# Hybrid sparse-attention transformer block with gated branch merge and feed-forward

A Trainium2 kernel in raw Bass, and a series of changes to it. Each change is traced through the code, then its result is given.

The kernel runs one transformer block on one core: input projections, attention branches, a gated merge, the output projection with residual, and a normalised feed-forward; the widths give `HT` = 4, `NT` = `KT` = 8 and `O_STEPS` = 16. Weights pass through a `Ring`: the sync engine loads an item into one of 2 `raw` slots, the scalar engine's `split_hi` copies it to one of 4 `hi` slots, Pool's `split_lo` subtracts to get `lo`, and the tensor engine multiplies with both parts. In the `O_STEPS` loops the tensor engine fills `psA`, the vector engine adds the residual into `hrow`, and the scalar engine squares the finished rows. Late in those loops `normed` scales a row tile into `hn`, `turn_h` transposes it into two `psT` banks, `turned_h` copies them to `hTh` and `h_lo` writes the remainder to `hTl`. Order between engines, and outside the tensor engine between two accesses of one engine to the same bytes, rests on counting semaphores such as `hn_done`, `ht_ps`, `hh_done`, `hl_done` and `h_done`.

## The inputs

The reference program's inputs, by name, type and shape:

~~~text
x: float32 [1, 1024, 1024]
norm_mix: float32 [1, 1024]
w_in: float32 [1, 1024, 4316]
cmp_pos_k: float32 [1, 32, 64]
cmp_w1_k: float32 [1, 2048, 256]
cmp_w2_k: float32 [1, 256, 64]
cmp_pos_v: float32 [1, 32, 64]
cmp_w1_v: float32 [1, 2048, 256]
cmp_w2_v: float32 [1, 256, 64]
w_branch_nsa: float32 [1, 512, 1024]
w_branch_dsa: float32 [1, 512, 1024]
w_out: float32 [1, 1024, 1024]
norm_ffn: float32 [1, 1024]
w_gate: float32 [1, 1024, 2816]
w_up: float32 [1, 1024, 2816]
w_down: float32 [1, 2816, 1024]
norm_final: float32 [1024]
~~~

## The kernel

This version passes the check below. Parts that the changes do not touch are left out, as marked.

~~~python
from contextlib import ExitStack
import concourse.bass as bass
import numpy as np
from concourse import mybir
F32 = mybir.dt.float32
F32R = mybir.dt.float32r
BF16 = mybir.dt.bfloat16
I32 = mybir.dt.int32
ALU = mybir.AluOpType
ACT = mybir.ActivationFunctionType
X = mybir.AxisListType.X
P = 128
HD = 64
NEG = -1e30
BIG = 1e4
EPS = 1e-6
def nth(keys):
    return {k: n + 1 for n, k in enumerate(keys)}
def hybrid_block(nc, A, out, scratch):
    _, S, D = A["x"].shape
    FF = A["w_gate"].shape[2]
    NT, KT, FT = S // P, D // P, FF // P
    HALF, HT = S // 2, S // 2 // P
    H, KV, G = 8, 2, 4
    IH = 4
    TOPK = 256
    WIN = 512
    SLC, NSLC, TOPN = 64, S // 64, 8
    CSTR, CBLK = 16, 32
    NW = (S - CBLK) // CSTR + 1
    JP = CBLK // 2
    HH = A["cmp_w1_k"].shape[2] // P
    off = np.cumsum([0, 512, 128, 128, 128, 128, 128, 128, 24, 512, 64, 64, 256, 64, 4]).tolist()
    (_, o_kc, _, _, _, o_kwn, _, _, o_qb, o_kb, _, _, _, _, o_gm) = off
    IDX, QB, CMP, WKV, QA = "idx", "qb", "cmp", "win", "qa"
    ORDER = [IDX, QB, CMP, WKV, QA]
    COLS = {IDX: (o_kb, o_gm - o_kb), QB: (o_qb, 512), CMP: (o_kc, 512), WKV: (o_kwn, 280), QA: (0, 512)}
    ROPED = {IDX: [(0, 1), (128, 5)], QB: [(0, 8)], CMP: [(0, 2), (256, 2)], WKV: [(0, 2)], QA: [(0, 8)]}
    QBLK = {IDX: [(128, 4, 2)], QB: [(0, 8, 0)], CMP: [], WKV: [], QA: [(0, 8, 0)]}
    KBLK = {IDX: [(0, 0), (384, 6)], QB: [], CMP: [(256, 0), (320, 2)], WKV: [(0, 0), (64, 2)], QA: []}
    GROUPS = {IDX: [4, 4], QB: [4, 4], CMP: [4, 2], WKV: [4], QA: [4, 4]}
# ... lines 42 to 45 left out
    def sem(name):
        return ctx.enter_context(nc.semaphore(name))
    def sb(stack, name, shape, dt=F32):
        return stack.enter_context(nc.sbuf_tensor(name, shape, dt))
# ... lines 50 to 61 left out
    TK = list(range(TOPK // P, NT))
# ... lines 63 to 72 left out
    def score_of(i):
        return score[:, sc_at[i]:sc_at[i] + P * (i + 1)]
# ... lines 75 to 77 left out
    RAW, RING = 2, 4
    def ring_memory(stack, tag):
        return ([sb(stack, f"{tag}_raw{n}", [P, 1024]) for n in range(RAW)],
                [sb(stack, f"{tag}_hi{n}", [P, 1024], F32R) for n in range(RING)],
                [sb(stack, f"{tag}_lo{n}", [P, 1024], F32R) for n in range(RING)])
    raw1, hi1, lo1 = ring_memory(one, "w1")
    zs = [sb(one, f"z{n}", [P, 512]) for n in range(2)]
# ... lines 85 to 90 left out
    with ExitStack() as s:
        XR = 4
# ... lines 93 to 124 left out
    PR = 3
# ... lines 126 to 174 left out
    psA = ctx.enter_context(nc.psum_tensor("psA", [P, 4, 512], F32))
    psT = ctx.enter_context(nc.psum_tensor("psT", [P, 4, 512], F32))
    psA2, psT2 = (ps[:].rearrange("p (a b) c -> p a (b c)", a=2) for ps in (psA, psT))
    TURN_AT = [12, 13, 14, 14]
    OUT_AT = 6
    def chunk_items(src, first, width):
        return [[(src[:, 2 * n:2 * n + 2, first:first + width], 0, 2, width)] for n in range(KT // 2)]
    items1 = sum((chunk_items(w_in, *COLS[c]) for c in ORDER), [])
    NCH = len(items1)
# ... lines 184 to 198 left out
    Z_STEPS, G_STEPS = 8 * len(ORDER), 4 * KT
    free1 = [8 * (n // 4) + 7 if n < NCH else Z_STEPS + 2 * (n - NCH) + 1 for n in range(len(items1))]
    M_STEPS, O_STEPS, F_STEPS = 2 * KT, 2 * NT, FT
    free2 = [2 * j + 1 for j in range(KT)] + [M_STEPS + 8 * (n // 4) + 7 for n in range(8)]
    for t in range(2):
        at = M_STEPS + O_STEPS + 2 * F_STEPS * t
        free2 += [at + n // 2 for n in range(2 * FT)] + [at + FT + n for n in range(FT)]
    class Ring:
        def __init__(self, tag, items, free, raw, hi, lo):
            self.items, self.free, self.raw, self.hi, self.lo = items, free, raw, hi, lo
            self.gone = []
            self.raw_in = [sem(f"{tag}_raw_in{n}") for n in range(RAW)]
            self.hi_done, self.lo_done, self.freed = sem(f"{tag}_hi"), sem(f"{tag}_lo"), sem(f"{tag}_free")
            self.landed, total = [], [0] * RAW
            for n, parts in enumerate(items):
                total[n % RAW] += 16 * len(parts)
                self.landed.append(total[n % RAW])
        def due(self, step, depth):
            return [n for n in range(depth, len(self.items)) if self.free[n - depth] == step]
        def used(self, n):
            parts = self.items[n]
            return parts[-1][1] + parts[-1][2] * parts[-1][3]
        def load(self, sp, n):
            if n >= RAW:
                sp.wait_ge(self.lo_done, n - RAW + 1)
            for src, at, k, w in self.items[n]:
                dst = self.raw[n % RAW][:, at:at + k * w].rearrange("p (k w) -> p k w", k=k)
                sp.dma_start(dst, src).then_inc(self.raw_in[n % RAW], 16)
        def split_hi(self, act, n):
            act.wait_ge(self.raw_in[n % RAW], self.landed[n])
            if n >= RING:
                act.wait_ge(*self.gone[n - RING])
            u = self.used(n)
            nc.scalar.copy(self.hi[n % RING][:, 0:u], self.raw[n % RAW][:, 0:u]).then_inc(self.hi_done, 1)
        def split_lo(self, pool, n):
            pool.wait_ge(self.hi_done, n + 1)
            u = self.used(n)
            nc.gpsimd.tensor_tensor(self.lo[n % RING][:, 0:u], self.raw[n % RAW][:, 0:u],
                                    self.hi[n % RING][:, 0:u].bitcast(F32), ALU.subtract).then_inc(self.lo_done, 1)
        def parts(self, n, k):
            return tuple(x[n % RING][:, 0:self.used(n)].rearrange("p (k w) -> p k w", k=k)
                         for x in (self.hi, self.lo))
    w1 = Ring("w1", items1, free1, raw1, hi1, lo1)
# ... lines 242 to 246 left out
    NA = 2 * NT
    LAST = len(zsteps) - 1
# ... lines 249 to 252 left out
    NU = len(units)
    units += [("dsa", i, h) for i in range(NT) for h in range(H)]
    BR = {"slc": 0, "win": 1, "dsa": 2}
    def keys_of(a, i):
        n = min(i + 1, WIN // P + 1) if a == "win" else i + 1
        return i + 1 - n, n
    def seg(n):
        return [(c, min(c + 512, n * P)) for c in range(0, n * P, 512)]
    E_LAG, T_LAG, V_LAG, F_LAG, Y_LAG = 1, 2, 3, 4, 6
    STEPS6 = len(units) + Y_LAG + 2
    C_BIAS, C_MAX, C_EXP, C_SUM, C_RECIP, C_TURN, C_RANK, C_OUT = 1, 2, 4, 5, 6, 8, 8, 9
    def at(u):
        return units[u] if 0 <= u < len(units) else (None, None, None)
    def cmp_tile(u, stage):
        for i in range(NT):
            if u - stage == (16 * i - 6 if i else 0):
                return i
        return None
    def y_of(u):
        a, i, h = at(u - Y_LAG)
        return (a, i) if a in ("slc", "dsa") and h == H - 1 else None
# ... lines 274 to 288 left out
    def by_act(key):
        return key[0] == "cp" or (key[0] == "p" and (key[1] + key[2]) % 2 == 0)
# ... lines 291 to 348 left out
    def tok(i):
        return slice(P * i, P * (i + 1))
    def heads(ap, n):
        return ap.rearrange("p (h d) -> p h d", h=n)
    N_CONST1 = 9
    N_CONST6 = N_CONST1 + 1 + 11
    def windows(eng, n, done):
        for g in range(KV):
            src = kcvcT[HD * g:HD * (g + 1), n, :].rearrange("p (c s) -> p s c", s=CSTR)
            for u in range(2):
                for j in range(2):
                    last = eng.tensor_tensor(
                        xc[n][HD * u:HD * (u + 1), 8 * j:8 * j + 8, g, 0:NW], src[:, u::2, j:j + NW],
                        posc[n][HD * g:HD * (g + 1), CSTR * j + u:CSTR * (j + 1):2].unsqueeze(2).to_broadcast([HD, 8, NW]),
                        ALU.add)
                    last.then_inc(done, 1)
    def evac_p(eng, copy, v, act_side):
        a, i, h = at(v)
        for g, (c0, c1) in enumerate(seg(keys_of(a, i)[1])):
            key = ("p", v, g)
            if by_act(key) != act_side:
                continue
            eng.wait_ge(t_ps, g6[key] + 1)
            if v >= 2:
                eng.wait_ge(pv_ps, v - 1)
            copy(pT[v % 2][:, c0 // P:c1 // P, :].rearrange("p k t -> p (k t)"), psT[:, g6[key] % 2, 0:c1 - c0])\
                .then_inc(t_act if act_side else t_dve, 1)
    @block.sync
    def _(sp):
        def load_x(i):
            if i >= XR:
                sp.wait_ge(xs_done, i - XR + 1)
            sp.dma_start(xr[i % XR][:], x_rows[i]).then_inc(x_in[i % XR], 16)
# ... lines 382 to 388 left out
        for i in range(XR, NT):
            load_x(i)
        for n in range(RAW, RAW + RING):
            w1.load(sp, n)
        def spill(q):
# ... lines 394 to 404 left out
        for q in range(Z_STEPS + 3):
            if q < Z_STEPS:
                for n in w1.due(q, RAW + RING):
                    w1.load(sp, n)
            if q >= 3:
                spill(q - 3)
        for g in range(G_STEPS):
            for n in w1.due(Z_STEPS + g, RAW + RING):
                w1.load(sp, n)
            sp.wait_ge(g_out, g + 1)
            sp.dma_start(gD[g // 2, :, HALF * (g % 2):HALF * (g % 2 + 1)], gst[g % 2][:])\
                .then_inc(g_stored[g % 2], 16)
        sp.wait_ge(g_ps, G_STEPS)
        sp.wait_ge(w1.lo_done, len(items1))
        sp.wait_ge(bl_done, Z_STEPS)
        sp.wait_ge(zt_ps, len(turned))
# ... lines 421 to 442 left out
        sp.wait_ge(t_dve, len(dve_took))
        for n in range(RAW + RING):
            w2.load(sp, n)
        sp.dma_start(gain2[:], A["norm_ffn"][0:1, :].to_broadcast([P, D])).then_inc(gain_in, 16)
        for m in range(M_STEPS):
            for n in w2.due(m - 2, RAW + RING):
                w2.load(sp, n)
            if m >= 2:
                sp.wait_ge(m_done, m - 1)
            j, half = m // 2, m % 2
            for b in range(2):
                sp.dma_start(gl[m % 2][:, b, :], gD[KT * b + j, :, HALF * half:HALF * (half + 1)])\
                    .then_inc(gl_in[m % 2], 16)
        sp.wait_ge(m_done, M_STEPS)
        for o in range(O_STEPS + 2):
            for n in w2.due(M_STEPS + o - 2, RAW + RING):
                w2.load(sp, n)
            if o >= O_STEPS:
                continue
            if o >= 2:
# ... lines 463 to 465 left out
        def store(i):
            sp.wait_ge(out_ready, i + 1)
            sp.dma_start(out_rows[i], hrow[:, i, :]).then_inc(stored, 16)
        for t in range(2):
            at_ = M_STEPS + O_STEPS + 2 * FT * t
            for f in range(FT):
                for n in w2.due(at_ + f, RAW + RING):
                    w2.load(sp, n)
                if t == 1 and OUT_AT <= f - 1 < OUT_AT + HT:
                    store(f - 1 - OUT_AT)
            for a in range(FT):
                for n in w2.due(at_ + FT + a, RAW + RING):
                    w2.load(sp, n)
                if t == 0 and a == FT // 2 - 1:
# ... lines 480 to 488 left out
        def made(ins):
            ins.then_inc(consts, 1)
            total[0] += 1
            pool.wait_ge(consts, total[0])
        def select(ap, keep, fill, first, per_row, pattern):
            made(pool.affine_select(out=ap, in_=ap, compare_op=keep, fill=fill, base=first,
                                    pattern=pattern, channel_multiplier=per_row))
# ... lines 496 to 524 left out
        def then(ins):
            ins.then_inc(pool_seq, 1)
            seq[0] += 1
            pool.wait_ge(pool_seq, seq[0])
        def block_scores(i):
            head = c_p[:].rearrange("p (a g) w -> p g a w", a=KV)
            then(nc.gpsimd.tensor_tensor(pg[:, :, 1:65], head[:, 0], head[:, 1], ALU.add))
            for g in range(2, G):
                then(nc.gpsimd.tensor_tensor(pg[:, :, 1:65], pg[:, :, 1:65], head[:, g], ALU.add))
            then(nc.gpsimd.tensor_tensor(bs[:], pg[:, :, 0:64:4], pg[:, :, 1:65:4], ALU.add))
            for k in (2, 3, 4):
                then(nc.gpsimd.tensor_tensor(bs[:], bs[:], pg[:, :, k:k + 64:4], ALU.add))
            then(nc.gpsimd.tensor_tensor(bs[:], bs[:], free_blk[:, i, :].unsqueeze(1).to_broadcast([P, KV, NSLC]), ALU.mult))
            nc.gpsimd.tensor_tensor(bs[:], bs[:], set_blk[:, i, :].unsqueeze(1).to_broadcast([P, KV, NSLC]), ALU.add)\
                .then_inc(bs_done, 1)
        def block_bias(i):
            n, w = 2 * (i + 1), P * (i + 1)
            pool.wait_ge(rank_done, i - TOPN // 2 + 1)
            pool.wait_ge(s_done, 16 * i)
            for a in range(KV):
                last = nc.gpsimd.tensor_copy(slcb[:, a, 0:w].rearrange("p (j s) -> p j s", s=SLC),
                                      rk[:, a, 0:n].unsqueeze(2).to_broadcast([P, n, SLC]))
            then(last)
            for a in range(KV):
                last = nc.gpsimd.tensor_tensor(slcb[:, a, w - P:w], slcb[:, a, w - P:w], causal[:, S - P:S], ALU.add)
            last.then_inc(sb_done, 1)
# ... lines 551 to 577 left out
    def _(act):
        a_ = nc.scalar
        for b in range(2):
# ... lines 581 to 593 left out
            for n in (2 * b, 2 * b + 1):
                w1.split_hi(act, n)
        def z_evac(q):
            c, i = zsteps[q]
# ... lines 598 to 655 left out
        def stage2(first, stop):
            for q in range(first, stop + 2):
                if q < stop:
                    for n in w1.due(q, RING):
                        w1.split_hi(act, n)
                    z_evac(q)
                if first <= q - 1 < stop:
                    block_hi(q - 1)
                if first <= q - 2 < stop:
                    turned_out(q - 2)
# ... lines 666 to 672 left out
        for g in range(G_STEPS):
            for n in w1.due(Z_STEPS + g, RING):
                w1.split_hi(act, n)
            act.wait_ge(g_ps, g + 1)
            if g >= 2:
# ... lines 678 to 691 left out
        for u in range(STEPS6):
# ... lines 693 to 703 left out
            v = u - E_LAG
            a, i, h = at(v)
            if a:
                n = P * keys_of(a, i)[1]
                act.wait_ge(s_done, v + 1)
                if v >= PR:
                    b, j, _ = at(v - PR)
                    act.wait_ge(t_ps, g6["p", v - PR, len(seg(keys_of(b, j)[1])) - 1] + 1)
                a_.activation(p_sb[v % PR][:, 0:n], s_sb[v % 2][:, 0:n], ACT.Exp, scale=-1.0,
                              bias=nmax[:, BR[a], i, h:h + 1],
                              accum_out=psum_p[:, BR[a], i, h:h + 1]).then_inc(p_done, 1)
            v = u - T_LAG
            if at(v)[0]:
                evac_p(act, a_.copy, v, True)
            i = cmp_tile(u, C_EXP)
            if i is not None:
                act.wait_ge(cs_out, i + 1)
                if i > TOPN // 2:
                    act.wait_ge(bs_done, i - TOPN // 2)
                a_.activation(c_p[:], c_s[:], ACT.Exp, scale=HD ** -0.5).then_inc(ce_done, 1)
        for n in range(RING):
            w2.split_hi(act, n)
        for m in range(M_STEPS):
            for n in w2.due(m, RING):
                w2.split_hi(act, n)
            act.wait_ge(m_done, m + 1)
            j, half = m // 2, m % 2
            a_.copy(mTh[:, j, HALF * half:HALF * (half + 1)], mf[m % 2][:]).then_inc(mh_done, 1)
        def squared(r, i, scratch):
            if r == 0 and i >= 1:
                act.wait_ge(hq_done, i)
            a_.activation(scratch, hrow[:, i, :], ACT.Square, accum_out=hstat[:, r, 0, i:i + 1]).then_inc(hq_done, 1)
        def root(r, c, n):
            act.wait_ge(hv_done, n)
            a_.activation(hstat[:, r, 2, c], hstat[:, r, 1, c], ACT.Sqrt).then_inc(hd_done, 1)
        def turned_h(i):
            b = i % HT
            for g in range(2):
                n = 2 * i + g
                act.wait_ge(ht_ps, n + 1)
                if n == 8:
                    act.wait_ge(f_ps, FT)
                a_.copy(hTh[:, 4 * g:4 * g + 4, tok(b)], psT[:, n % 4, :].rearrange("p (k t) -> p k t", k=4))\
                    .then_inc(hh_done, 1)
        def act_hi(fc):
            act.wait_ge(af_done, fc + 1)
            if fc >= FT:
                act.wait_ge(d_ps, 8)
            a_.copy(aTh[:, fc % FT, :], af[fc % 2][:]).then_inc(ah_done, 1)
        for o in range(O_STEPS):
            for n in (w2.due(M_STEPS + o - 1, RING) if o else []):
                w2.split_hi(act, n)
            for b in range(HT):
                if o == TURN_AT[b] + 1:
                    turned_h(b)
            if o == O_STEPS - 1:
                for n in w2.due(M_STEPS + o, RING):
                    w2.split_hi(act, n)
            if o >= NT:
                act.wait_ge(h_done, o + 1)
                squared(0, o - NT, squares[:])
            if o == O_STEPS - HT - 1:
                root(0, slice(0, HT), 1)
        root(0, slice(HT, NT), 2)
        for t in range(2):
            step = M_STEPS + O_STEPS + 2 * FT * t
            for f in range(FT):
                fc = FT * t + f
                for n in w2.due(step + f, RING):
                    w2.split_hi(act, n)
                act.wait_ge(f_ps, fc + 1)
                if fc >= 2:
                    act.wait_ge(af_done, fc - 1)
                if f < 2:
                    act.wait_ge(ht_ps, 2 * HT * (t + 1))
                a_.activation(sg[fc % 2][:], psA[:, 2 * (fc % 2), :], ACT.Silu).then_inc(sg_done, 1)
                if f >= 1:
                    act_hi(fc - 1)
                if t == 1 and f < HT:
                    if f == 0:
                        act.wait_ge(d_done, 8)
                    squared(1, f, psT2[:, f % 2, :])
                if t == 1 and f == OUT_AT - 1:
                    root(1, slice(0, HT), 3)
            act_hi(FT * t + FT - 1)
            for a in range(FT):
                for n in w2.due(step + FT + a, RING):
                    w2.split_hi(act, n)
                if t == 0 and a % 2 and a // 2 < HT:
                    turned_h(HT + a // 2)
        for b in range(HT):
            act.wait_ge(d_done, 12 + b + 1)
            if b >= 2:
                act.wait_ge(hq_done, NT + HT + b - 1)
            squared(1, HT + b, psA2[:, b % 2, :])
            root(1, slice(HT + b, HT + b + 1), 4 + b)
    @block.tensor
    def _(pe):
        def three(ps, pairs, start=True, stop=True):
            for n, ((ah, al), (bh, bl)) in enumerate(pairs):
                first, last = start and n == 0, stop and n == len(pairs) - 1
                pe.matmul(ps, ah, bh, start=first, stop=False)
                pe.matmul(ps, ah, bl, start=False, stop=False)
                mm = pe.matmul(ps, al, bh, start=False, stop=last)
            return mm
        def turn4(bank, blocks):
            for n, src in enumerate(blocks):
                mm = pe.transpose(bank[:, P * n:P * (n + 1)], src, ident[:])
            return mm
        pe.wait_ge(consts, 2)
        for n in range(NA):
            i, g = n // 2, n % 2
            pe.wait_ge(xs_done, i + 1)
            if n >= 4:
                pe.wait_ge(xl_done, n - 3)
            turn4(psT[:, n % 4, :], [xs[i % 2][:, P * k:P * (k + 1)] for k in range(4 * g, 4 * g + 4)]).then_inc(xt_ps, 1)
        def z_step(q):
            c, i = zsteps[q]
            width = COLS[c][1]
            if q >= 4:
                pe.wait_ge(z_out, q - 3)
            if q == NT:
                pe.wait_ge(sc_done, len(iunits))
            if q == 0:
                pe.wait_ge(xl_done, NA)
            for a in range(KT // 2):
                n = 4 * (q // NT) + a
                if i == 0:
                    pe.wait_ge(w1.lo_done, n + 1)
                hi, lo = w1.parts(n, 2)
                mm = three(psA[:, q % 4, 0:width],
                           [((xTh[:, 2 * a + k, tok(i)], xTl[:, 2 * a + k, tok(i)]), (hi[:, k, :], lo[:, k, :]))
                            for k in range(2)], a == 0, a == KT // 2 - 1)
# ... lines 837 to 850 left out
        def stage2(first, stop):
            for q in range(first, stop + 2):
                if q < stop:
                    z_step(q)
                if first <= q - 2 < stop:
                    z_turn(q - 2)
        def scores(ps, q_, k_hi, k_lo, n):
            for c0, c1 in seg(n):
                pe.matmul(ps[:, c0:c1], q_, k_hi[:, c0:c1], start=True, stop=False)
                mm = pe.matmul(ps[:, c0:c1], q_, k_lo[:, c0:c1], start=False, stop=True)
            return mm
# ... lines 862 to 869 left out
        for g in range(G_STEPS):
            n, half = NCH + g // 2, slice(HALF * (g % 2), HALF * (g % 2 + 1))
            pe.wait_ge(w1.lo_done, n + 1)
            if g < 4:
                pe.wait_ge(z_out, Z_STEPS - 3 + g)
# ... lines 875 to 901 left out
        def group(key):
            n = g6[key]
            if n >= 2:
                before = groups6[n - 2]
                pe.wait_ge(*((t_act, act_took[before]) if by_act(before) else (t_dve, dve_took[before])))
            return psT[:, n % 2, :]
        def accumulator(key):
            n = o6[key]
            if n >= 2:
                pe.wait_ge(o_out, o_took[opened[n - 2]])
            return psT[:, 2 + n % 2, :]
# ... lines 913 to 957 left out
                    ps, q_ = bank[:, HD * h:HD * (h + 1)], qt[i % 2][:, h, :]
                    pe.matmul(ps, q_, kcm[:, h // G, 0, :], start=True, stop=False)
                    mm = pe.matmul(ps, q_, kcm[:, h // G, 1, :], start=False, stop=True)
                mm.then_inc(t_ps, 1)
            i = cmp_tile(u, C_TURN)
            if i is not None:
                pe.wait_ge(cp_done, i + 1)
                turn4(group(("cp", i, 0)), [c_p[:, 2 * n:2 * n + 2, :].rearrange("p a w -> p (a w)") for n in range(4)])\
                    .then_inc(t_ps, 1)
            i = cmp_tile(u, C_OUT)
            if i is not None:
                pe.wait_ge(t_act, act_took["cp", i, 0])
                bank = group(("co", i, 0))
                for n in range(4):
                    mm = pe.matmul(bank[:, P * n:P * (n + 1)], c_pT[:, n, :], vbd[:, 2 * n // G, :], start=True, stop=True)
                mm.then_inc(t_ps, 1)
            if y_of(u):
                a, i = y_of(u)
                pe.wait_ge(*((y_done, 2 * i + 2) if a == "slc" else (o_out, o_took[a, i])))
                y = ya[(ysteps["y", a, i] - 1) % 2]
                turn4(group(("y", a, i)), [y[:, P * k:P * (k + 1)] for k in range(4)]).then_inc(t_ps, 1)
        pe.wait_ge(t_dve, len(dve_took))
        pe.wait_ge(s_done, len(units))
        for m in range(M_STEPS):
            j, half = m // 2, slice(HALF * (m % 2), HALF * (m % 2 + 1))
            pe.wait_ge(w2.lo_done, j + 1)
            if m >= 2:
                pe.wait_ge(m_done, m - 1)
            hi, lo = w2.parts(j, KT)
            for b, set_ in enumerate(("nsa", "dsa")):
                mm = three(psA[:, 2 * (m % 2) + b, :],
                           [((hi[:, 4 * b + k, :], lo[:, 4 * b + k, :]), (yTh[set_][:, k, half], yTl[set_][:, k, half]))
                            for k in range(4)])
            mm.then_inc(m_ps, 1)
        def turn_h(i):
            pe.wait_ge(hn_done, i + 1)
            for g in range(2):
                n = 2 * i + g
                if n >= 4:
                    pe.wait_ge(hl_done, n - 3)
                turn4(psT[:, n % 4, :], [hn[i % 2][:, P * k:P * (k + 1)] for k in range(4 * g, 4 * g + 4)])\
                    .then_inc(ht_ps, 1)
        for o in range(O_STEPS):
            n, i = o // NT, o % NT
            if o >= 4:
                pe.wait_ge(h_done, o - 3)
            else:
                pe.wait_ge(m_done, M_STEPS - 1 + o // 2)
            for a in range(KT // 2):
                item = KT + 4 * n + a
                if o == 0:
                    pe.wait_ge(ml_done, 4 * a + 3)
                elif o == HT:
                    pe.wait_ge(ml_done, M_STEPS)
                if i == 0:
                    pe.wait_ge(w2.lo_done, item + 1)
                hi, lo = w2.parts(item, 2)
                mm = three(psA[:, o % 4, :], [((mTh[:, 2 * a + k, tok(i)], mTl[:, 2 * a + k, tok(i)]), (hi[:, k, :], lo[:, k, :]))
                                              for k in range(2)], a == 0, a == KT // 2 - 1)
                if i == NT - 1 and a < KT // 2 - 1:
                    mm.then_inc(w2.freed, 1)
            mm.then_inc(o_ps, 1)
            for b in range(HT):
                if TURN_AT[b] == o:
                    turn_h(b)
        pe.wait_ge(h_done, O_STEPS - 2)
        item = KT + 8
        for t in range(2):
            pe.wait_ge(hl_done, 8 * (t + 1))
            for f in range(FT):
                fc = FT * t + f
                if fc == 1:
                    pe.wait_ge(h_done, O_STEPS)
                if t == 1 and f < 2:
                    pe.wait_ge(d_done, 4)
                if fc >= 2:
                    pe.wait_ge(af_done, fc - 1)
                for b in range(2):
                    pe.wait_ge(w2.lo_done, item + 1)
                    hi, lo = w2.parts(item, KT)
                    mm = three(psA[:, 2 * (fc % 2) + b, :],
                               [((hi[:, k, :], lo[:, k, :]), (hTh[:, k, :], hTl[:, k, :])) for k in range(KT)])
                    item += 1
                mm.then_inc(f_ps, 1)
            def down(n, a, b, item):
                banks, end = psA if n == 0 else psT, a == FT // 2 - 1
                if a == 0:
                    if n == 0:
                        pe.wait_ge(af_done, FT * (t + 1) - 1 + b // 2)
                    elif t == 1:
                        pe.wait_ge(d_done, 8)
                        pe.wait_ge(hd_done, 3)
                    else:
                        pe.wait_ge(hl_done, 2 * NT)
                hi, lo = w2.parts(item, 2)
                mm = three(banks[:, b, :],
                           [((aTh[:, 2 * a + k, tok(b)], aTl[:, 2 * a + k, tok(b)]), (hi[:, k, :], lo[:, k, :]))
                            for k in range(2)], a == 0, end)
                if end:
                    mm.then_inc(d_ps, 1)
                return mm
            for n in range(2):
                together = 3 if (t, n) == (1, 1) else 1
                for a in range(FT // 2 - together + 1):
                    for k in range(together if a == FT // 2 - together else 1):
                        pe.wait_ge(w2.lo_done, item + k + 1)
                    pe.wait_ge(al_done, FT * t + 2 * a + 2)
                    if a == FT // 2 - together:
                        pe.wait_ge(al_done, FT * (t + 1))
                    for b in range(HT):
                        for k in range(together if a == FT // 2 - together else 1):
                            mm = down(n, a + k, b, item + k)
                    if a < FT // 2 - 1 and together == 1 or a < FT // 2 - together:
                        mm.then_inc(w2.freed, 1)
                    item += 1
                    if (t, n) == (0, 0) and a % 2 and a // 2 < HT:
                        turn_h(HT + a // 2)
    @block.vector
    def _(dve):
        v_ = nc.vector
        seq = [0]
        def signal(ins):
            ins.then_inc(dve_seq, 1)
            seq[0] += 1
            return seq[0]
        def then(ins):
            ins.then_inc(dve_seq, 1)
            seq[0] += 1
            dve.wait_ge(dve_seq, seq[0])
        def rstd(st, c):
            then(v_.reciprocal(st[:, 3, c], st[:, 2, c]))
            then(v_.tensor_tensor(st[:, 4, c], st[:, 3, c], st[:, 3, c], ALU.mult))
            then(v_.tensor_tensor(st[:, 4, c], st[:, 4, c], st[:, 1, c], ALU.mult))
            then(v_.tensor_scalar(st[:, 4, c], st[:, 4, c], -0.5, 1.5, ALU.mult, ALU.add))
            then(v_.tensor_tensor(st[:, 3, c], st[:, 3, c], st[:, 4, c], ALU.mult))
        def x_lo(i):
            for n in (2 * i, 2 * i + 1):
                g = n % 2
                dve.wait_ge(xh_done, n + 1)
                v_.tensor_tensor(xTl[:, 4 * g:4 * g + 4, tok(i)], psT[:, n % 4, :].rearrange("p (k t) -> p k t", k=4),
                                 xTh[:, 4 * g:4 * g + 4, tok(i)].bitcast(F32), ALU.subtract).then_inc(xl_done, 1)
        for b in range(2):
            c = slice(HT * b, HT * (b + 1))
            dve.wait_ge(sq_done, HT * (b + 1))
            v_.tensor_scalar(stat[:, 1, c], stat[:, 0, c], 1.0 / D, EPS, ALU.mult, ALU.add).then_inc(var_done, 1)
            dve.wait_ge(var_done, b + 1)
            dve.wait_ge(sd_done, b + 1)
            rstd(stat, c)
            for i in range(HT * b, HT * (b + 1)):
                if i == 0:
                    dve.wait_ge(gain_in, 16)
                if i >= 2:
                    dve.wait_ge(xt_ps, 2 * (i - 1))
# ... lines 1111 to 1128 left out
            def out_of(col, w):
                return (kcvc[q % 2] if c == CMP and col == 0 else r)[:, col:col + w]
# ... lines 1131 to 1170 left out
        NTK = len(TK)
        R = slice(0, NTK)
        def counts(threshold):
            done = []
            for n, i in enumerate(TK):
                if n >= 2:
                    dve.wait_ge(dve_seq, done[n - 2])
                done.append(signal(v_.tensor_scalar((tk_gt, tk_eq)[n % 2][:, 0:P * (i + 1)], score_of(i), threshold(n),
                                                    None, ALU.is_ge, ALU.add, accum_out=count[:, n:n + 1])))
            dve.wait_ge(dve_seq, done[-1])
        def bisect_start():
            dve.wait_ge(sc_done, len(iunits))
            counts(lambda n: 0.0)
            v_.memset(bit_cur[:], 0)
            then(v_.tensor_scalar(bit_flip[:, R], count[:, R], float(TOPK), -1.0, ALU.is_lt, ALU.mult))
        def bisect(bit):
            then(v_.tensor_scalar(bit_try[:, R], bit_cur[:, R], 1 << bit, None, ALU.bitwise_or))
            then(v_.tensor_tensor(bit_try[:, R], bit_try[:, R], bit_flip[:, R], ALU.bitwise_xor))
            counts(lambda n: bit_try[:, n:n + 1].bitcast(F32))
            then(v_.tensor_scalar(bit_keep[:, R], count[:, R], float(TOPK), float(1 << bit), ALU.is_ge, ALU.mult))
            then(v_.tensor_tensor(bit_cur[:, R], bit_cur[:, R], bit_keep[:, R], ALU.bitwise_or))
# ... lines 1192 to 1233 left out
        def cmp_bias(i):
            dve.wait_ge(t_ps, g6["cs", i, 0] + 1)
            if i == 0:
                dve.wait_ge(consts, N_CONST6)
            v_.tensor_tensor(c_s[:], heads(psT[:, g6["cs", i, 0] % 2, :], H),
                             cmpb[:, i, :].unsqueeze(1).to_broadcast([P, H, 64]), ALU.add).then_inc(t_dve, 1)
        def cmp_max(i):
            dve.wait_ge(t_dve, dve_took["cs", i, 0])
            v_.tensor_reduce(c_st[:, 0, :], c_s[:], X, ALU.max).then_inc(cm_done, 1)
        def cmp_sum(i):
            dve.wait_ge(ce_done, i + 1)
            return signal(v_.tensor_reduce(c_st[:, 1, :], c_p[:], X, ALU.add))
        def cmp_recip(i):
            dve.wait_ge(dve_seq, c_summed[i])
            if i == 0:
                then(v_.reciprocal(c_st[:, 2, :], c_st[:, 1, :]))
                v_.tensor_scalar(c_st[:, 2, :], c_st[:, 2, :], seen[:, 0:1], None, ALU.mult).then_inc(cr_done, 1)
            else:
                dve.wait_ge(cp_done, i)
                v_.reciprocal(c_st[:, 2, :], c_st[:, 1, :]).then_inc(cr_done, 1)
# ... lines 1254 to 1287 left out
        def row_recip(a, i):
            dve.wait_ge(p_done, units.index((a, i, H - 1)) + 1)
            return signal(v_.reciprocal(psum_r[:, BR[a], i, :], psum_p[:, BR[a], i, :]))
        def row_gate(a, i):
            branch, r = 1 if a == "slc" else 2, psum_r[:, BR[a], i, :]
            dve.wait_ge(dve_seq, rowed[a, i])
            return signal(v_.tensor_tensor(r, r, nsa_gate[:, i, H * branch:H * (branch + 1)], ALU.mult))
# ... lines 1295 to 1308 left out
        def cmp_out(i):
            n = ysteps["y", "slc", i]
            dve.wait_ge(t_ps, g6["co", i, 0] + 1)
            if n > 2:
                dve.wait_ge(t_ps, g6[groups_y[n - 3]] + 1)
            v_.tensor_tensor(heads(ya[(n - 1) % 2][:], H), heads(psT[:, g6["co", i, 0] % 2, :], H),
                             nsa_gate[:, i, 0:H].unsqueeze(2).to_broadcast([P, H, HD]), ALU.mult).then_inc(t_dve, 1)
# ... lines 1316 to 1347 left out
            if a and h == H - 1:
                scaled(a, i)
        def merged_lo(m):
            j, half = m // 2, slice(HALF * (m % 2), HALF * (m % 2 + 1))
            dve.wait_ge(mh_done, m + 1)
            v_.tensor_tensor(mTl[:, j, half], mf[m % 2][:], mTh[:, j, half].bitcast(F32), ALU.subtract).then_inc(ml_done, 1)
        for m in range(M_STEPS):
            dve.wait_ge(m_ps, m + 1)
            dve.wait_ge(gl_in[m % 2], 32 * (m // 2 + 1))
            if m >= 1:
                dve.wait_ge(m_done, m)
            v_.tensor_tensor(ma[:], psA[:, 2 * (m % 2), :], gl[m % 2][:, 0, :], ALU.mult)
            then(v_.tensor_tensor(mb[:], psA[:, 2 * (m % 2) + 1, :], gl[m % 2][:, 1, :], ALU.mult))
            if m >= 2:
                dve.wait_ge(mh_done, m - 1)
                dve.wait_ge(ml_done, m - 1)
            v_.tensor_tensor(mf[m % 2][:], ma[:], mb[:], ALU.add).then_inc(m_done, 1)
            if m >= 1:
                merged_lo(m - 1)
        merged_lo(M_STEPS - 1)
        def rooted(r, c, n, squares_done):
            dve.wait_ge(hq_done, squares_done)
            v_.tensor_scalar(hstat[:, r, 1, c], hstat[:, r, 0, c], 1.0 / D, EPS, ALU.mult, ALU.add).then_inc(hv_done, 1)
            dve.wait_ge(hv_done, n)
            dve.wait_ge(hd_done, n)
            rstd(hstat[:, r], c)
        def normed(i):
            if i >= 2:
                dve.wait_ge(ht_ps, 2 * (i - 1))
            v_.scalar_tensor_tensor(out=hn[i % 2][:], in0=hrow[:, i, :], scalar=hstat[:, 0, 3, i:i + 1], in1=gain2[:],
                                    op0=ALU.mult, op1=ALU.mult).then_inc(hn_done, 1)
        def h_lo(i):
            for g in range(2):
                n = 2 * i + g
                dve.wait_ge(hh_done, n + 1)
                v_.tensor_tensor(hTl[:, 4 * g:4 * g + 4, tok(i % HT)], psT[:, n % 4, :].rearrange("p (k t) -> p k t", k=4),
                                 hTh[:, 4 * g:4 * g + 4, tok(i % HT)].bitcast(F32), ALU.subtract).then_inc(hl_done, 1)
        def act_lo(fc):
            dve.wait_ge(ah_done, fc + 1)
            v_.tensor_tensor(aTl[:, fc % FT, :], af[fc % 2][:], aTh[:, fc % FT, :].bitcast(F32), ALU.subtract)\
                .then_inc(al_done, 1)
        def scaled_out(i):
            v_.scalar_tensor_tensor(out=hrow[:, i, :], in0=hrow[:, i, :], scalar=hstat[:, 1, 3, i:i + 1],
                                    in1=gain2[:], op0=ALU.mult, op1=ALU.mult).then_inc(out_ready, 1)
        def down_sum(t, n, b):
            dve.wait_ge(d_ps, 8 * t + 4 * n + b + 1)
            piece = hrow[:, HT * t + b, 512 * n:512 * (n + 1)]
            v_.tensor_tensor(piece, piece, (psA if n == 0 else psT)[:, b, :], ALU.add).then_inc(d_done, 1)
        for o in range(O_STEPS):
            n, i = o // NT, o % NT
            for b in range(HT):
                if o == TURN_AT[b] + 1:
                    h_lo(b)
                    if b + 2 < HT:
                        normed(b + 2)
            dve.wait_ge(o_ps, o + 1)
            dve.wait_ge(xl_in[o % 2], 16 * (o // 2 + 1))
            v_.tensor_tensor(hrow[:, i, 512 * n:512 * (n + 1)], psA[:, o % 4, :], xl[o % 2], ALU.add).then_inc(h_done, 1)
            if o == O_STEPS - HT - 1:
                rooted(0, slice(0, HT), 1, HT)
                dve.wait_ge(gain_in, 32)
                normed(0)
                normed(1)
        rooted(0, slice(HT, NT), 2, NT)
        for t in range(2):
            for f in range(FT):
                fc = FT * t + f
                dve.wait_ge(sg_done, fc + 1)
                if f < 2:
                    dve.wait_ge(ht_ps, 2 * HT * (t + 1))
                if fc >= 2:
                    dve.wait_ge(ah_done, fc - 1)
                    dve.wait_ge(al_done, fc - 1)
                v_.tensor_tensor(af[fc % 2][:], sg[fc % 2][:], psA[:, 2 * (fc % 2) + 1, :], ALU.mult).then_inc(af_done, 1)
                if f >= 1:
                    act_lo(fc - 1)
                if t == 1 and f == OUT_AT - 1:
                    rooted(1, slice(0, HT), 3, NT + HT)
                    dve.wait_ge(gain_in, 48)
                if t == 1 and OUT_AT <= f < OUT_AT + HT:
                    scaled_out(f - OUT_AT)
            act_lo(FT * t + FT - 1)
            if t == 0:
                dve.wait_ge(al_done, FT)
                normed(HT)
                normed(HT + 1)
                for b in range(HT):
                    h_lo(HT + b)
                    if b + 2 < HT:
                        normed(HT + b + 2)
            for n in range(2):
                for b in range(HT):
                    down_sum(t, n, b)
                    if (t, n) == (1, 1):
                        rooted(1, slice(HT + b, HT + b + 1), 4 + b, NT + HT + b + 1)
                        scaled_out(HT + b)
    ctx.close()
INS = ["x", "norm_mix", "w_in", "cmp_pos_k", "cmp_w1_k", "cmp_w2_k", "cmp_pos_v", "cmp_w1_v", "cmp_w2_v",
       "w_branch_nsa", "w_branch_dsa", "w_out", "norm_ffn", "w_gate", "w_up", "w_down", "norm_final"]
def rope_tables(seq):
    half = HD // 2
    freq = (10000.0 ** (-np.arange(half, dtype=np.float64) / half)).astype(np.float32)
    angle = np.arange(seq, dtype=np.float32)[:, None] * freq[None, :]
    cos, sin = np.cos(angle), np.sin(angle)
    return np.concatenate([cos, cos], 1), np.concatenate([-sin, sin], 1)
def kernel(**inputs):
    import concourse.bacc as bacc
    from concourse.bass_utils import run_bass_kernel_spmd
    nc = bacc.Bacc("TRN2", target_bir_lowering=False, num_devices=1)
    arrays = {name: np.ascontiguousarray(inputs[name]) for name in INS}
    seq, d = arrays["x"].shape[1:]
    arrays["rope_cos"], arrays["rope_sin"] = rope_tables(seq)
    feeds = {f"in_{name}_dram": a for name, a in arrays.items()}
    A = {name: nc.dram_tensor(f"in_{name}_dram", a.shape, F32, kind="ExternalInput").ap() for name, a in arrays.items()}
    out = nc.dram_tensor("out_dram", (1, seq, d), F32, kind="ExternalOutput").ap()
    nt = seq // P
    scratch = {name: nc.dram_tensor(f"scratch_{name}", shape, F32, kind="Internal").ap() for name, shape in {
# ... lines 1465 to 1470 left out
~~~

## The check

Each version is built for the chip and then run in the instruction-level simulator with its race detector on. The run must end, and the outputs must be finite and agree with the reference within bounds. A version can fail by a data race (a PSUM bank conflict among them), a semaphore race, a deadlock, NaN or inf, wrong values, a read of memory that it has not written, or a refusal by the build. The simulator fills memory that was never written with NaN and refuses most reads of bytes that still belong to an earlier tile.

## Change 1, to the kernel above

~~~diff
--- before.py
+++ after.py
@@ -751,19 +751,18 @@
                 act.wait_ge(d_ps, 8)
             a_.copy(aTh[:, fc % FT, :], af[fc % 2][:]).then_inc(ah_done, 1)
         for o in range(O_STEPS):
-            for n in (w2.due(M_STEPS + o - 1, RING) if o else []):
+            for n in w2.due(M_STEPS + o - 1, RING):
                 w2.split_hi(act, n)
-            for b in range(HT):
-                if o == TURN_AT[b] + 1:
-                    turned_h(b)
-            if o == O_STEPS - 1:
-                for n in w2.due(M_STEPS + o, RING):
-                    w2.split_hi(act, n)
             if o >= NT:
                 act.wait_ge(h_done, o + 1)
                 squared(0, o - NT, squares[:])
             if o == O_STEPS - HT - 1:
                 root(0, slice(0, HT), 1)
+            for b in range(HT):
+                if o == TURN_AT[b] + 1:
+                    turned_h(b)
+        for n in w2.due(M_STEPS + O_STEPS - 1, RING):
+            w2.split_hi(act, n)
         root(0, slice(HT, NT), 2)
         for t in range(2):
             step = M_STEPS + O_STEPS + 2 * FT * t
@@ -783,7 +782,7 @@
                     if f == 0:
                         act.wait_ge(d_done, 8)
                     squared(1, f, psT2[:, f % 2, :])
-                if t == 1 and f == OUT_AT - 1:
+                if t == 1 and f == HT:
                     root(1, slice(0, HT), 3)
             act_hi(FT * t + FT - 1)
             for a in range(FT):
@@ -1005,12 +1004,12 @@
                 pe.wait_ge(m_done, M_STEPS - 1 + o // 2)
             for a in range(KT // 2):
                 item = KT + 4 * n + a
+                if i == 0:
+                    pe.wait_ge(w2.lo_done, item + 1)
                 if o == 0:
                     pe.wait_ge(ml_done, 4 * a + 3)
                 elif o == HT:
                     pe.wait_ge(ml_done, M_STEPS)
-                if i == 0:
-                    pe.wait_ge(w2.lo_done, item + 1)
                 hi, lo = w2.parts(item, 2)
                 mm = three(psA[:, o % 4, :], [((mTh[:, 2 * a + k, tok(i)], mTl[:, 2 * a + k, tok(i)]), (hi[:, k, :], lo[:, k, :]))
                                               for k in range(2)], a == 0, a == KT // 2 - 1)
@@ -1057,7 +1056,7 @@
                     mm.then_inc(d_ps, 1)
                 return mm
             for n in range(2):
-                together = 3 if (t, n) == (1, 1) else 1
+                together = RING if (t, n) == (1, 1) else 1
                 for a in range(FT // 2 - together + 1):
                     for k in range(together if a == FT // 2 - together else 1):
                         pe.wait_ge(w2.lo_done, item + k + 1)
@@ -1395,11 +1394,6 @@
             v_.tensor_tensor(piece, piece, (psA if n == 0 else psT)[:, b, :], ALU.add).then_inc(d_done, 1)
         for o in range(O_STEPS):
             n, i = o // NT, o % NT
-            for b in range(HT):
-                if o == TURN_AT[b] + 1:
-                    h_lo(b)
-                    if b + 2 < HT:
-                        normed(b + 2)
             dve.wait_ge(o_ps, o + 1)
             dve.wait_ge(xl_in[o % 2], 16 * (o // 2 + 1))
             v_.tensor_tensor(hrow[:, i, 512 * n:512 * (n + 1)], psA[:, o % 4, :], xl[o % 2], ALU.add).then_inc(h_done, 1)
@@ -1408,6 +1402,11 @@
                 dve.wait_ge(gain_in, 32)
                 normed(0)
                 normed(1)
+            for b in range(HT):
+                if o == TURN_AT[b] + 1:
+                    h_lo(b)
+                    if b + 2 < HT:
+                        normed(b + 2)
         rooted(0, slice(HT, NT), 2, NT)
         for t in range(2):
             for f in range(FT):
~~~

The change moves `turned_h`, `h_lo`, `normed` and the last splits later, drops the `if o` guard, moves `root(1, slice(0, HT), 3)` to `f == HT`, reorders two tensor-engine waits and sets `together` to `RING`. Two things are to be checked: whether each `w2` item is split exactly once, and whether `hv_done` can reach 3 without activations that the scalar engine issues after that `root`.

In the scalar engine's `for m` loop, m = 15 gives `w2.due(m, RING)` item 11, since `free2[7]` is 2 * 7 + 1 = 15. Without the guard, o = 0 evaluates `w2.due(M_STEPS + o - 1, RING)`, which is step 15 and item 11 again. This second `split_hi(11)` awaits the same `raw_in` count and the same `self.gone[7]`, both already met, and copies `raw[1]` into `hi[3]` once more.

Pool's `split_lo(11)`, released by `hi_done` at 12, reads `hi[3]`. `split_hi` has no wait on `lo_done`, and the `m_done` count of 16 awaited in between rests on matmuls of items 0 to 7 and on gate loads that the sync engine issues after awaiting `lo_done` at 11, which stops short of `split_lo(11)`. The second write of `hi[3]` is therefore unordered with Pool's read: a data race.

`root(1, slice(0, HT), 3)` awaits `hv_done` at 3, which `rooted` supplies on the vector engine at f = 5, after `sg_done` at `FT` + 6. The scalar engine issues that activation at f = 5, behind its own wait at f = 4, so the circle closes. That deadlock lies in the pass t = 1, long after o = 0, so the race is met first.

Verdict: it fails with a data race.

Result: the version failed with a data race.

~~~text
RaceCondition: Single-core race (core 0)
WRITE(w2_hi3) without proper synchronization with prior op READ(w2_hi3) which is Pool instruction #166, but this WRITE is only synchronized with Pool instructions through #165.
Prior Instruction I-1078 :  PL TensorTensor wait:S[w2_hi]>=12 out=[dt.float32r@w2_lo3_set:[[1024, 128], [1, 1024]]] in=[dt.float32@w2_raw1_set:[[1024, 128], [1, 1024]], dt.float32@w2_hi3_set:[[1024, 128], [1, 1024]]] op=AluOpType.subtract  update:S[w2_lo]++1
Current Instruction I-3331 : ACT TensorCopy wait:S[m_ps]>=16 out=[dt.float32r@w2_hi3_set:[[1024, 128], [1, 1024]]] in=[dt.float32@w2_raw1_set:[[1024, 128], [1, 1024]]]  update:S[w2_hi]++1
~~~

## Change 2, to the kernel above

~~~diff
--- before.py
+++ after.py
@@ -753,17 +753,16 @@
         for o in range(O_STEPS):
             for n in (w2.due(M_STEPS + o - 1, RING) if o else []):
                 w2.split_hi(act, n)
-            for b in range(HT):
-                if o == TURN_AT[b] + 1:
-                    turned_h(b)
-            if o == O_STEPS - 1:
-                for n in w2.due(M_STEPS + o, RING):
-                    w2.split_hi(act, n)
             if o >= NT:
                 act.wait_ge(h_done, o + 1)
                 squared(0, o - NT, squares[:])
             if o == O_STEPS - HT - 1:
                 root(0, slice(0, HT), 1)
+            for b in range(HT):
+                if o == TURN_AT[b] + 1:
+                    turned_h(b)
+        for n in w2.due(M_STEPS + O_STEPS - 1, RING):
+            w2.split_hi(act, n)
         root(0, slice(HT, NT), 2)
         for t in range(2):
             step = M_STEPS + O_STEPS + 2 * FT * t
@@ -1005,6 +1004,8 @@
                 pe.wait_ge(m_done, M_STEPS - 1 + o // 2)
             for a in range(KT // 2):
                 item = KT + 4 * n + a
+                if i == 0:
+                    pe.wait_ge(w2.lo_done, item + 1)
                 if o == 0:
                     pe.wait_ge(ml_done, 4 * a + 3)
                 elif o == HT:
@@ -1057,7 +1058,7 @@
                     mm.then_inc(d_ps, 1)
                 return mm
             for n in range(2):
-                together = 3 if (t, n) == (1, 1) else 1
+                together = RING if (t, n) == (1, 1) else 1
                 for a in range(FT // 2 - together + 1):
                     for k in range(together if a == FT // 2 - together else 1):
                         pe.wait_ge(w2.lo_done, item + k + 1)
@@ -1395,11 +1396,6 @@
             v_.tensor_tensor(piece, piece, (psA if n == 0 else psT)[:, b, :], ALU.add).then_inc(d_done, 1)
         for o in range(O_STEPS):
             n, i = o // NT, o % NT
-            for b in range(HT):
-                if o == TURN_AT[b] + 1:
-                    h_lo(b)
-                    if b + 2 < HT:
-                        normed(b + 2)
             dve.wait_ge(o_ps, o + 1)
             dve.wait_ge(xl_in[o % 2], 16 * (o // 2 + 1))
             v_.tensor_tensor(hrow[:, i, 512 * n:512 * (n + 1)], psA[:, o % 4, :], xl[o % 2], ALU.add).then_inc(h_done, 1)
@@ -1408,6 +1404,11 @@
                 dve.wait_ge(gain_in, 32)
                 normed(0)
                 normed(1)
+            for b in range(HT):
+                if o == TURN_AT[b] + 1:
+                    h_lo(b)
+                    if b + 2 < HT:
+                        normed(b + 2)
         rooted(0, slice(HT, NT), 2, NT)
         for t in range(2):
             for f in range(FT):
~~~

The change moves `turned_h`, the last `split_hi` calls, `h_lo` and `normed` later in the `O_STEPS` loops, adds an earlier `lo_done` wait and sets `together` to `RING`. Two things are to be checked: whether the waits among `turn_h`, `turned_h`, `h_lo` and `normed` can all be met in the new order, and whether the last `RING` items can all be split before any is freed.

At o = 13 the vector engine adds first, raising `h_done` to 14. The scalar engine awaits that 14, squares, then runs `turned_h(0)` on `ht_ps` 1 and 2 from the tensor engine's step 12. `h_lo(0)` now follows the addition, so it gets `hh_done` 2, and `normed(2)` raises `hn_done` to 3. In step 14 the tensor engine raises `o_ps` to 15 before `turn_h(2)`, which needs `hn_done` 3 and `hl_done` 2. That `o_ps` feeds the next addition, then `turned_h(1)`, `h_lo(1)` and `normed(3)`, which give `turn_h(3)` `hn_done` 4 and `hl_done` 4. Step 15 drains tiles 2 and 3. Every wait looks back, so no circle forms.

Steps 16 to 30 are split inside the loop and step 31, items 16 to 19, once after it; the repeated `lo_done` wait asks for the same count.

With `together` at 4 the last four items occupy the four `hi` slots. Their splits await `gone` for the eighth to the fifth item from the end, whose uses end before the joint step at a = `FT // 2` - 4. No split awaits the four unfreed items.

Verdict: it passes the check.

Result: the version passed the check.

## Change 3, to the kernel above

~~~diff
--- before.py
+++ after.py
@@ -764,6 +764,11 @@
                 squared(0, o - NT, squares[:])
             if o == O_STEPS - HT - 1:
                 root(0, slice(0, HT), 1)
+            for b in range(HT):
+                if o == TURN_AT[b] + 1:
+                    turned_h(b)
+        for n in w2.due(M_STEPS + O_STEPS - 1, RING):
+            w2.split_hi(act, n)
         root(0, slice(HT, NT), 2)
         for t in range(2):
             step = M_STEPS + O_STEPS + 2 * FT * t
@@ -1005,6 +1010,8 @@
                 pe.wait_ge(m_done, M_STEPS - 1 + o // 2)
             for a in range(KT // 2):
                 item = KT + 4 * n + a
+                if i == 0:
+                    pe.wait_ge(w2.lo_done, item + 1)
                 if o == 0:
                     pe.wait_ge(ml_done, 4 * a + 3)
                 elif o == HT:
@@ -1395,11 +1402,6 @@
             v_.tensor_tensor(piece, piece, (psA if n == 0 else psT)[:, b, :], ALU.add).then_inc(d_done, 1)
         for o in range(O_STEPS):
             n, i = o // NT, o % NT
-            for b in range(HT):
-                if o == TURN_AT[b] + 1:
-                    h_lo(b)
-                    if b + 2 < HT:
-                        normed(b + 2)
             dve.wait_ge(o_ps, o + 1)
             dve.wait_ge(xl_in[o % 2], 16 * (o // 2 + 1))
             v_.tensor_tensor(hrow[:, i, 512 * n:512 * (n + 1)], psA[:, o % 4, :], xl[o % 2], ALU.add).then_inc(h_done, 1)
~~~

The change adds a second `turned_h` loop and a further `split_hi` of the last due items on the scalar engine, repeats a `lo_done` wait on the tensor engine, and removes the `h_lo`/`normed` loop from the vector engine's `O_STEPS` loop. Two things are to be checked: whether `hn_done` and `hl_done` reach the counts `turn_h` awaits, and whether `hi_done` and `hh_done` count each item once.

With the vector loop removed, only `normed(0)` and `normed(1)` run among the `O_STEPS`, so `hn_done` stays at 2 and `hl_done` at 0. At o = 14 the tensor engine raises `o_ps` to 15 and enters `turn_h(2)`, which awaits `hn_done` at 3. The next `normed` call, `normed(HT)`, is behind the vector engine's wait for `o_ps` at 16, and that increment belongs to the tensor engine's o = 15. This circle is a deadlock.

The scalar engine meets another fault before it. At o = 13 it runs `turned_h(0)`, awaits `h_done` at 14, squares a tile after `hq_done` at 5, and runs `turned_h(0)` again. The vector engine no longer awaits `hh_done` in this loop, so `h_done` at 14 says nothing about the first copies, and `hq_done` 5 comes from a square issued before them. The second copy needs only `ht_ps` at 1, long met, and rewrites `hTh[:, 0:4, tok(0)]` unordered with the first write: a data race.

It comes first because step 13 needs nothing the tensor engine does from o = 14 on. The repeated split of items 16 to 19 lies behind the stall.

Verdict: it fails with a data race.

Result: the version failed with a data race.

~~~text
RaceCondition: Single-core race (core 0)
WRITE(hTh) without proper synchronization with prior op WRITE(hTh) which is Activation instruction #780, but this WRITE is only synchronized with Activation instructions through #779.
Prior Instruction I-3358 : ACT TensorCopy wait:S[ht_ps]>=1 out=[dt.float32r@hTh_set:[[4096, 128], [512, 4], [1, 128]]] in=[dt.float32@psT_set:[[2048, 128], [1, 512]]]  update:S[hh]++1
Current Instruction I-3365 : ACT TensorCopy wait:S[ht_ps]>=1 out=[dt.float32r@hTh_set:[[4096, 128], [512, 4], [1, 128]]] in=[dt.float32@psT_set:[[2048, 128], [1, 512]]]  update:S[hh]++1
~~~

## Change 4, on top of change 2

~~~diff
--- before.py
+++ after.py
@@ -1004,8 +1004,6 @@
                 pe.wait_ge(m_done, M_STEPS - 1 + o // 2)
             for a in range(KT // 2):
                 item = KT + 4 * n + a
-                if i == 0:
-                    pe.wait_ge(w2.lo_done, item + 1)
                 if o == 0:
                     pe.wait_ge(ml_done, 4 * a + 3)
                 elif o == HT:
@@ -1058,7 +1056,7 @@
                     mm.then_inc(d_ps, 1)
                 return mm
             for n in range(2):
-                together = RING if (t, n) == (1, 1) else 1
+                together = 3 if (t, n) == (1, 1) else 1
                 for a in range(FT // 2 - together + 1):
                     for k in range(together if a == FT // 2 - together else 1):
                         pe.wait_ge(w2.lo_done, item + k + 1)
~~~

The change removes the earlier of the tensor engine's two `lo_done` waits in the `O_STEPS` loop and sets `together` in the last down projection back to 3. Two things are to be checked: whether the remaining `lo_done` wait precedes every first read of an item through `w2.parts`, and whether the `freed` increments with `together` at 3 match the counts that `split_hi` awaits from `gone`.

Inside `for a in range(KT // 2):` the version it starts from holds two identical waits for `w2.lo_done` at `item + 1`, with only the `ml_done` wait between them. The remaining one, under `if i == 0:`, stands directly before `hi, lo = w2.parts(item, 2)`. It runs at o = 0 for items 8 to 11 and at o = 8 for items 12 to 15. The seven steps after each reread the same four items, which are released only at `i == NT - 1`. Every first read thus follows its item's split.

In the last down projection, `together` at 3 makes a run from 0 to `FT // 2` - 3. An increment of `freed` follows each a below `FT // 2` - 3. Compared with 4 this adds one, for the fourth item from the end, after all the others, so no earlier count shifts.

`split_hi` awaits `self.gone[n - RING]`, at most the fifth item from the end, so the extra count is never needed. The joint step awaits `lo_done` for the last three items. The final one reuses the slot of the fifth from the end, freed at a = `FT // 2` - 5, so its split can proceed.

Verdict: it passes the check.

Result: the version passed the check.
